# Double-buffering all eight gate and up weight chunks in the MoE, with a repacked SBUF scratch area and a shared early/late buffer

A Trainium2 kernel in raw Bass, reviewed for correctness before it was run.

## The reference

~~~python
import math
import jax, jax.numpy as jnp
from jax import lax
import numpy as np
D_MODEL = 1024
BATCH = 1
SEQ = 256
DEPTH = 2
N_A_LAYERS = DEPTH // 2
N_B_LAYERS = DEPTH - N_A_LAYERS
HGRN_HEADS = 8
HGRN_DK = D_MODEL // HGRN_HEADS
HGRN_DV = D_MODEL // HGRN_HEADS
HGRN_CHUNK = 64
DIFF_HEADS = 8
DIFF_DH = D_MODEL // (2 * DIFF_HEADS)
DIFF_DV = 2 * DIFF_DH
Q_BLOCK = 128
N_EXPERTS = 16
N_GROUPS = 4
EXPERTS_PER_GROUP = N_EXPERTS // N_GROUPS
TOP_K = 2
D_EXPERT = 512
MOE_BLOCK = 128
DEEPNORM_ALPHA = (2.0 * DEPTH) ** 0.25
DEEPNORM_BETA = (8.0 * DEPTH) ** -0.25
LN_EPS = 1e-5
RMS_EPS = 1e-6
kernel_name = "yoco_hgrn2_diffattn_grouped_moe"
def layer_norm(x, g, b):
    xf = x.astype(jnp.float32)
    mu = jnp.mean(xf, axis=-1, keepdims=True)
    var = jnp.mean(jnp.square(xf - mu), axis=-1, keepdims=True)
    return ((xf - mu) * lax.rsqrt(var + LN_EPS) * g + b).astype(x.dtype)
def rms_norm(xf, g):
    return xf * lax.rsqrt(jnp.mean(jnp.square(xf), axis=-1, keepdims=True) + RMS_EPS) * g
def hgrn2_mixer(x, w_in, lb, norm_g, w_out):
    B, S, _ = x.shape
    H, DK, DV, C = HGRN_HEADS, HGRN_DK, HGRN_DV, HGRN_CHUNK
    f32 = jnp.float32
    proj = jnp.einsum('bsd,de->bse', x, w_in)
    q, fl, v, g = jnp.split(proj, 4, axis=-1)
    f = lb + (1.0 - lb) * jax.nn.sigmoid(fl.astype(f32))
    log_f = jnp.log(f)
    k = 1.0 - f
    def to_chunks(t):
        return t.astype(f32).reshape(B, S // C, C, H, t.shape[-1] // H).transpose(1, 0, 3, 2, 4)
    causal = jnp.tril(jnp.ones((C, C), dtype=bool))
    def step(state, inp):
        qc, kc, vc, lfc = inp
        b = jnp.cumsum(lfc, axis=2)
        ref = b[:, :, C // 2 - 1:C // 2, :]
        scores = jnp.einsum('bhtd,bhsd->bhts', qc * jnp.exp(b - ref), kc * jnp.exp(ref - b))
        scores = jnp.where(causal, scores, 0.0)
        o = (jnp.einsum('bhts,bhsv->bhtv', scores, vc)
             + jnp.einsum('bhtd,bhdv->bhtv', qc * jnp.exp(b), state))
        b_last = b[:, :, -1:, :]
        new_state = (jnp.exp(b_last)[:, :, 0, :, None] * state
                     + jnp.einsum('bhsd,bhsv->bhdv', kc * jnp.exp(b_last - b), vc))
        return new_state, o
    state0 = jnp.zeros((B, H, DK, DV), f32)
    _, o = lax.scan(step, state0, (to_chunks(q), to_chunks(k), to_chunks(v), to_chunks(log_f)))
    o = o.transpose(1, 0, 3, 2, 4).reshape(B, S, H, DV)
    o = rms_norm(o, norm_g).reshape(B, S, H * DV) * jax.nn.sigmoid(g.astype(f32))
    return jnp.einsum('bse,ed->bsd', o.astype(x.dtype), w_out)
def shared_kv(x, kv_w):
    B, S, _ = x.shape
    kv = jnp.einsum('bsd,de->bse', x, kv_w)
    kpart, vpart = jnp.split(kv, [2 * DIFF_HEADS * DIFF_DH], axis=-1)
    k = kpart.reshape(B, S, DIFF_HEADS, 2, DIFF_DH).transpose(0, 2, 3, 1, 4)
    v = vpart.reshape(B, S, DIFF_HEADS, DIFF_DV).transpose(0, 2, 1, 3)
    return k, v
def diff_attention(x, k, v, w_q, lam, subln_g, w_out, lambda_init):
    B, S, _ = x.shape
    H, DH, DV = DIFF_HEADS, DIFF_DH, DIFF_DV
    NB = S // Q_BLOCK
    q = jnp.einsum('bsd,de->bse', x, w_q).reshape(B, S, H, 2, DH).transpose(0, 2, 3, 1, 4)
    q = q * (DH ** -0.5)
    lamf = lam.astype(jnp.float32)
    lam_val = (jnp.exp(jnp.sum(lamf[0] * lamf[1])) - jnp.exp(jnp.sum(lamf[2] * lamf[3]))
               + lambda_init)
    q_blocks = q.reshape(B, H, 2, NB, Q_BLOCK, DH).transpose(3, 0, 1, 2, 4, 5)
    kpos = jnp.arange(S)
    def attend(inp):
        qb, bi = inp
        qpos = bi * Q_BLOCK + jnp.arange(Q_BLOCK)
        s = jnp.einsum('bhcqd,bhckd->bhcqk', qb, k).astype(jnp.float32)
        s = jnp.where(kpos[None, :] <= qpos[:, None], s, -jnp.inf)
        p = jax.nn.softmax(s, axis=-1)
        a = p[:, :, 0] - lam_val * p[:, :, 1]
        return jnp.einsum('bhqk,bhkv->bhqv', a.astype(v.dtype), v)
    o = lax.map(attend, (q_blocks, jnp.arange(NB)))
    o = o.transpose(1, 0, 3, 2, 4).reshape(B, S, H, DV).astype(jnp.float32)
    o = rms_norm(o, subln_g) * (1.0 - lambda_init)
    return jnp.einsum('bse,ed->bsd', o.reshape(B, S, H * DV).astype(x.dtype), w_out)
def moe_ffn(x, router_w, router_b, w_gate, w_up, w_down):
    B, S, D = x.shape
    NB = S // MOE_BLOCK
    xb = x.reshape(B, NB, MOE_BLOCK, D).transpose(1, 0, 2, 3).reshape(NB, B * MOE_BLOCK, D)
    expert_group = jnp.arange(N_EXPERTS) // EXPERTS_PER_GROUP
    def block(xt):
        probs = jax.nn.softmax((xt @ router_w).astype(jnp.float32), axis=-1)
        sel = probs + router_b
        gscore = lax.top_k(sel.reshape(-1, N_GROUPS, EXPERTS_PER_GROUP), TOP_K)[0].sum(-1)
        gbest = jnp.argmax(gscore, axis=-1)
        in_group = expert_group[None, :] == gbest[:, None]
        _, idx = lax.top_k(jnp.where(in_group, sel, -jnp.inf), TOP_K)
        gates = jnp.take_along_axis(probs, idx, axis=-1)
        gates = gates / jnp.sum(gates, axis=-1, keepdims=True)
        comb = jnp.sum(jax.nn.one_hot(idx, N_EXPERTS, dtype=jnp.float32) * gates[..., None], axis=1)
        h = (jax.nn.silu(jnp.einsum('td,edf->tef', xt, w_gate))
             * jnp.einsum('td,edf->tef', xt, w_up))
        h = h * comb[:, :, None].astype(h.dtype)
        return jnp.einsum('tef,efd->td', h, w_down)
    y = lax.map(block, xb)
    return y.reshape(NB, B, MOE_BLOCK, D).transpose(1, 0, 2, 3).reshape(B, S, D)
def setup_inputs(seed: int = 0) -> dict:
    key = jax.random.key(seed)
    ks = jax.random.split(key, 20)
    D = D_MODEL
    nrm = jax.random.normal
    f32 = jnp.float32
    d_a = HGRN_HEADS * HGRN_DK
    d_bq = 2 * DIFF_HEADS * DIFF_DH
    d_bv = DIFF_HEADS * DIFF_DV
    return {
        "x": nrm(ks[0], (BATCH, SEQ, D), f32),
        "a_w_in": nrm(ks[1], (N_A_LAYERS, D, 4 * d_a), f32) * D ** -0.5,
        "a_lb": nrm(ks[2], (N_A_LAYERS + 1, d_a), f32) * 0.1,
        "a_norm_g": 1.0 + 0.02 * nrm(ks[3], (N_A_LAYERS, HGRN_HEADS, HGRN_DV), f32),
        "a_w_out": nrm(ks[4], (N_A_LAYERS, d_a, D), f32) * d_a ** -0.5 * DEEPNORM_BETA,
        "kv_w": nrm(ks[5], (D, d_bq + d_bv), f32) * D ** -0.5,
        "b_w_q": nrm(ks[6], (N_B_LAYERS, D, d_bq), f32) * D ** -0.5,
        "b_lam": nrm(ks[7], (N_B_LAYERS, 4, DIFF_DH), f32) * 0.1,
        "b_subln_g": 1.0 + 0.02 * nrm(ks[8], (N_B_LAYERS, DIFF_DV), f32),
        "b_w_out": nrm(ks[9], (N_B_LAYERS, d_bv, D), f32) * d_bv ** -0.5 * DEEPNORM_BETA,
        "ln1_g": 1.0 + 0.02 * nrm(ks[10], (DEPTH, D), f32),
        "ln1_b": 0.02 * nrm(ks[11], (DEPTH, D), f32),
        "ln2_g": 1.0 + 0.02 * nrm(ks[12], (DEPTH, D), f32),
        "ln2_b": 0.02 * nrm(ks[13], (DEPTH, D), f32),
        "router_w": nrm(ks[14], (D, N_EXPERTS), f32) * D ** -0.5,
        "router_b": 0.01 * nrm(ks[15], (N_EXPERTS,), f32),
        "moe_w_gate": nrm(ks[16], (DEPTH, N_EXPERTS, D, D_EXPERT), f32) * D ** -0.5,
        "moe_w_up": nrm(ks[17], (DEPTH, N_EXPERTS, D, D_EXPERT), f32) * D ** -0.5,
        "moe_w_down": nrm(ks[18], (DEPTH, N_EXPERTS, D_EXPERT, D), f32) * D_EXPERT ** -0.5 * DEEPNORM_BETA,
    }
def reference(x, a_w_in, a_lb, a_norm_g, a_w_out, kv_w, b_w_q, b_lam, b_subln_g, b_w_out,
              ln1_g, ln1_b, ln2_g, ln2_b, router_w, router_b, moe_w_gate, moe_w_up, moe_w_down):
    lb_all = jnp.cumsum(jax.nn.softmax(a_lb.astype(jnp.float32), axis=0), axis=0)
    k_sh, v_sh = None, None
    for l in range(DEPTH):
        if l < N_A_LAYERS:
            mix = hgrn2_mixer(x, a_w_in[l], lb_all[l], a_norm_g[l], a_w_out[l])
        else:
            if l == N_A_LAYERS:
                k_sh, v_sh = shared_kv(x, kv_w)
            j = l - N_A_LAYERS
            lambda_init = 0.8 - 0.6 * math.exp(-0.3 * l)
            mix = diff_attention(x, k_sh, v_sh, b_w_q[j], b_lam[j], b_subln_g[j], b_w_out[j],
                                 lambda_init)
        x = layer_norm(DEEPNORM_ALPHA * x + mix, ln1_g[l], ln1_b[l])
        ffn = moe_ffn(x, router_w, router_b, moe_w_gate[l], moe_w_up[l], moe_w_down[l])
        x = layer_norm(DEEPNORM_ALPHA * x + ffn, ln2_g[l], ln2_b[l])
    return x
_drawn_inputs = setup_inputs
def setup_inputs(seed=0):
    import zlib
    import numpy as np
    out = dict(_drawn_inputs(seed))
    spreads = {}
    factors = {'a_norm_g': 4.729, 'b_subln_g': 5.101}
    for name, (base, spread) in spreads.items():
        noise = np.random.default_rng([zlib.crc32(name.encode()), seed]).standard_normal(out[name].shape)
        drawn = base * np.exp(spread * noise) if base else spread * noise
        out[name] = __import__('jax').numpy.asarray(drawn.astype(out[name].dtype))
    for name, factor in factors.items():
        out[name] = (out[name] * factor).astype(out[name].dtype)
    return out
~~~

## The kernel before

This version passed the check below.

Parts that the change does not touch are left out, as marked.

~~~python
import itertools
import math
from contextlib import ExitStack
import concourse.bass as bass
from concourse import mybir
F32 = mybir.dt.float32
F32R = mybir.dt.float32r
BF16 = mybir.dt.bfloat16
I32 = mybir.dt.int32
ALU = mybir.AluOpType
ACT = mybir.ActivationFunctionType
AX = mybir.AxisListType
P = 128
D = 1024
T = 256
TT = T // P
KT = D // P
LAYERS = 2
HEADS = 8
CHUNK = 64
DH = 64
E = 16
GROUPS = 4
F = 512
FT = F // P
SLOTS = 64
PAIRS = E // 2
COLS = 512
CHUNK_SIZE = KT // 2 * COLS
SHARE = 32
ALPHA = (2.0 * LAYERS) ** 0.25
LAMBDA_INIT = 0.8 - 0.6 * math.exp(-0.3 * 1)
LN_EPS = 1e-5
RMS_EPS = 1e-6
BIG = 1e30
TINY = 1e-37
SCALE = DH ** -0.5
SMALL = 8 * 16
ROUTER = 7 * 16
LOG_EXP = "natural_log_exp_and_others"
(F0, F1, V0, V1, Q0, Q1, G0, G1, AO0, AO1, K0, BQ0, K1, BQ1, BV0, BV1, BO0, BO1) = range(18)
COLUMNS = (F0, F1, Q0, Q1, K0, BQ0, K1, BQ1)
PIECES = ([(n, part) for n in range(F0, G1 + 1) for part in range(2)]
          + [(AO0, 0), (AO1, 0), (AO0, 1), (AO1, 1)]
          + [(n, part) for n in range(K0, BV1 + 1) for part in range(2)]
          + [(BO0, 0), (BO1, 0), (BO0, 1), (BO1, 1)])
A_PIECES = PIECES.index((K0, 0))
HALF_K = KT // 2
RING = 12
CHUNKS = 12
HI = 3
SPARE = 4
TWICE = 7
LAST = COLS + 64
ROUNDS = 8
FIRST_CHUNK = (A_PIECES, len(PIECES))
GATE, UP, DOWN = range(3)
BANK_A, BANK_B, BANK_C, BANK_D = 4, 5, 6, 7
TURN_BANKS = (BANK_C, BANK_D, 0, 1)
def chunk_of(matrix, part, e):
    return 4 * matrix + 2 * part + e
def piece_slot(i):
    return i % RING
def chunk_slot(layer, c):
    return (FIRST_CHUNK[layer] + c) % RING
def build(nc, ins, out):
    ctx = ExitStack()
    with ctx:
        def sb(name, shape, dt=F32):
            return ctx.enter_context(nc.sbuf_tensor(name, shape, dt))
        def sem(name):
            return ctx.enter_context(nc.semaphore(name))
        with nc.sbuf_tensor("ring_lo0", [P, RING // 2, HALF_K, COLS], F32R) as ring_lo0, \
                nc.sbuf_tensor("ring_lo1", [P, RING // 2, HALF_K, COLS], F32R) as ring_lo1, \
                nc.sbuf_tensor("w_hi", [P, HI, HALF_K, COLS], F32R) as w_hi, \
                nc.sbuf_tensor("x_hi", [P, KT, T], F32R) as x_hi:
            pass
        weights = sb("weights", [P, RING + SPARE + 1, HALF_K, COLS])
        ring = weights[:, 0:RING, :, :]
        spare = weights[:, RING:RING + SPARE, :, :]
        last_place = weights[:, RING + SPARE, :, :]
        def low_part(i):
            half, slot_ = divmod(piece_slot(i), RING // 2)
            return (ring_lo0, ring_lo1)[half][:, slot_, :, :]
        K = 256
        with nc.sbuf_tensor("rounded", [P, 54 * K], F32R) as rounded:
            pass
        scratch = sb("scratch", [P, 54 * K])
        x = sb("x_sb", [P, TT, D])
        with nc.sbuf_tensor("x_lo", [P, KT, T], F32R) as x_lo:
            pass
        xT = sb("xT", [P, KT, T])
        ident = sb("ident", [P, P])
        causal = sb("causal", [P, P], I32)
        later = sb("later", [P, P], BF16)
        ones16 = sb("ones16", [P, P], BF16)
        ones = sb("ones", [P, P])
        zeros16 = sb("zeros16", [P, P], BF16)
        iota = sb("iota", [P, T])
        seg = sb("seg", [P, 2 * T])
        ident16 = sb("ident16", [P, P], BF16)
        ident_r = sb("ident_r", [P, P], F32R)
        amask = sb("amask", [P, P], BF16)
        margin = sb("margin", [P, 4, 4])
        both = sb("both", [P, TT * E], BF16)
        ROWS_IN = 25 + 8 * KT
        prow = sb("prow", [ROWS_IN, P])
        pcol = sb("pcol", [P, ROWS_IN])
        lb = sb("lb", [P, 2 * HEADS])
        ln1_col = sb("ln1_col", [P, 2, LAYERS, KT])
        lam_in = sb("lam_in", [P, 4, DH])
        lam = sb("lam", [P, 8])
        lam_p = sb("lam_p", [P, 2, DH])
        router = sb("router", [P, KT, E])
        scaled_router = sb("scaled_router", [P, KT, LAYERS, 2, E])
        router_sums = sb("router_sums", [P, LAYERS, 2, E])
        router_bias = sb("router_bias", [P, E])
        stats = sb("stats", [P, TT, 2, 6])
        mv = sb("mv", [P, TT, 2])
        rs = sb("rs", [P, 5, 2 * HEADS])
        ss = sb("ss", [P, 2 * HEADS])
        def at(place, *shape, parts=P, home=scratch):
            size = math.prod(shape)
            assert 0 <= place and place + size <= 54 * K
            ap = home[0:parts, place:place + size]
            names = "abc"[:len(shape)]
            if len(shape) == 1:
                return ap
            return ap.rearrange(f"p ({' '.join(names)}) -> p {' '.join(names)}", **dict(zip(names, shape)))
        v = last_place.rearrange("p k n -> p (k n)").rearrange("p (t n) -> p t n", t=TT)
        hb, hd, hk, hf = (at(8 * K * i, 4, 2 * T) for i in range(4))
        e2 = at(32 * K, 2, 2 * T)
        scm = at(36 * K, 2, 2 * T)
        o3 = at(40 * K, 3, D)
        o = o3[:, 0:TT, :]
        third = o3[:, 2, :].rearrange("p (a h n) -> p a h n", a=4, h=2)
        kbT, state = third[:, 0], third[:, 1]
        junk = at(52 * K, 2 * T)
        elast = sb("elast", [P, 4, 2, 2])
        iota_i = e2[:, 0, 0:T].bitcast(I32)
        ln2_gb = at(0, 2, D)
        g = at(8 * K, TT, D)
        y_hi = at(16 * K, KT, T, home=rounded)
        y_lo = at(24 * K, KT, T, home=rounded)
        kT = at(16 * K, KT, T)
        qT = at(24 * K, KT, T)
        s_ex = at(32 * K, 2, 2, 3 * P)
        TURNED = 6
        aT = [at(8 * K + 3 * P * i, 3, P) for i in range(TURNED - 1)] + [at(38 * K, 3, P)]
        amx = sb("amx", [P, 2, 4])
        asum = sb("asum", [P, HEADS, TT, 2])
        arec = sb("arec", [P, 2, TT, 2])
        floor = sb("floor", [P, TT, HEADS])
        rt = sb("rt", [P, 8, TT * E])
        fold = sb("fold", [P, E])
        rg = sb("rg", [P, 11, TT * E])
        round_e, round_c = (rg[0:1, row, 0:ROUNDS].bitcast(I32) for row in (2, 3))
        expert_f, before_f = rg[0:1, 4, 0:ROUNDS], rg[0:1, 5, 0:ROUNDS]
        versus = sb("versus", [P, TT * GROUPS, 4, 4])
        ended = versus[0:1, :, :, :].rearrange("p g a b -> p (g a b)").rearrange("p (r e) -> p r e", r=ROUNDS)
        slot = sb("slot", [P, TT, E])
        gate = sb("gate", [P, TT, E])
        slot_of = sb("slot_of", [P, TT, 4 * (PAIRS + 1)])
        gate_of = sb("gate_of", [P, TT, 4 * PAIRS])
        second_f = rg[:, 6, 0:PAIRS]
        second = sb("second", [1, PAIRS], I32)
        count_f = sb("count_f", [1, 4, E])
        rounds = sb("rounds", [1, 1], I32)
        xn = v
        LATE = (0, 46 * K)
        late = [at(first, HALF_K, COLS) for first in LATE] + [last_place]
        xr_lo = x_lo[:, :, :].rearrange("p k t -> p (k t)").rearrange("p (t n) -> p t n", t=TT)
        place = [8 * K]
        def carve(*shape, parts=P, home=scratch):
            ap = at(place[0], *shape, parts=parts, home=home)
            place[0] += math.prod(shape)
            return ap
        pick = carve(TT, 8, SHARE, home=rounded)
        pick_g = carve(TT, 4, SHARE)
        xe = carve(KT, 4 * SLOTS)
        silu = carve(F)
        lgT = silu[:, 0:T].rearrange("p (t n) -> p t n", t=TT)
        hid_place = place[0]
        hid = carve(F)
        hT = carve(FT, 2 * SLOTS)
        ln1_gb = at(place[0], 2, D)
        ys_hi = carve(D, home=rounded)
        ys_lo = carve(D, home=rounded)
        put = carve(T, home=rounded)
        gslot = sb("gslot", [P, 1])
        o_pick = carve(TT, 2, SLOTS, home=rounded)
        o_pick_g = carve(TT, 2, SLOTS)
        o_ys = at(place[0], COLS)
        o_xe = carve(KT, SLOTS)
        o_rows = at(hid_place, D)
        o_h, o_silu = hid[0:SLOTS, :], hid
        o_hT = at(hid_place + F, FT, SLOTS)
        o_put = at(hid_place + F + FT * SLOTS, T)
        o_gslot = sb("o_gslot", [P, 1])
        xr_hi = carve(TT, D, home=rounded)
        assert place[0] == 46 * K
        o_weights = [spare[:, c, :, :] for c in range(SPARE)] + late[1:]
        def o_weight(matrix, part):
            return o_weights[2 * matrix + part]
        ps = ctx.enter_context(nc.psum_tensor("ps", [P, 8, COLS], F32))
        x_in = [sem(f"x_in{half}") for half in range(2)]
        zeros_ready = sem("zeros_ready")
        w_first_in = sem("w_first_in")
        w_first = sem("w_first")
        small_in = sem("small_in")
        router_in = sem("router_in")
        ln_in = sem("ln_in")
        arrive = [sem(f"arrive{s}") for s in range(RING)]
        spare_in = [sem(f"spare_in{s}") for s in range(TWICE)]
        hi_ready = sem("hi_ready")
        lo_ready = sem("lo_ready")
        half_done = sem("half_done")
        proj_ready = sem("proj_ready")
        x_hi_ready = sem("x_hi_ready")
        x_hi_dve = sem("x_hi_dve")
        x_lo_ready = sem("x_lo_ready")
        out_sem = sem("out_sem")
        consts_ready = sem("consts_ready")
        pool_step = sem("pool_step")
        dve_step = sem("dve_step")
        act_step = sem("act_step")
# ... lines 227 to 357 left out
        def ln_col(i, bias, k):
            layer, which = divmod(i, 2)
            if which == 0:
                return ln1_col[:, bias, layer, k:k + 1]
            col = 25 + (2 * bias + layer) * KT + k
            return pcol[:, col:col + 1]
        def loads_before(slot_, piece, layers):
            count = sum(piece_slot(i) == slot_ for i in range(piece))
            for layer in range(layers):
                count += sum((PAIRS // 2 if c < TWICE else PAIRS) for c in range(CHUNKS) if chunk_slot(layer, c) == slot_)
            return count
        def piece_arrival(i):
            slot_ = piece_slot(i)
            return arrive[slot_], 16 * (loads_before(slot_, i, int(i >= A_PIECES)) + 1)
        def chunk_arrival(layer, two, odd, c):
            if c < TWICE and odd:
                return spare_in[c], 16 * two + 16 * (PAIRS // 2 * layer + 1)
            slot_ = chunk_slot(layer, c)
            before = 16 * (loads_before(slot_, FIRST_CHUNK[layer], layer) + 1)
            return arrive[slot_], 16 * two + before if c < TWICE else 32 * two + 16 * odd + before
        def chunk_place(layer, odd, c):
            if c < TWICE and odd:
                return spare[:, c, :, :] if c < SPARE else late[c - SPARE]
            return ring[:, chunk_slot(layer, c), :, :]
        def chunk_places(layer, odd, c):
            if odd and c == SPARE:
                return scratch, *LATE
            first, other = ((RING + min(i, SPARE) if odd and i < TWICE else chunk_slot(layer, i)) * CHUNK_SIZE
                            for i in (c, c + 1))
            return weights[:, :, :, :].rearrange("p s k n -> p (s k n)"), first, other
        def multiplied(i):
            n, part = PIECES[i]
            return (proj_ready, 2 * n + 2) if part else (half_done, n + 1)
        def chunk_read(number, matrix, part):
            if matrix == DOWN:
                return (yd_ps if part else down_half), number
            return (up_ps if matrix == UP else gate_ps), 2 * number - 1 + part
        GATHERS = PAIRS + 1
        def gathered(layer, two, odd):
            return GATHERS * layer + 2 * two + (3 if odd else 1)
        def picked(layer, two, odd):
            return (PAIRS // 2 + 1) * layer + two + (2 if odd else 1)
        def of_pair(ap, i):
            return ap.rearrange("p t (e i) -> p t e i", e=2)[:, :, :, i]
        def columns_of(odd):
            return slice(0, 2 * SLOTS) if odd else slice(2 * SLOTS, 4 * SLOTS)
        block = ctx.enter_context(nc.Block())
        @block.sync
        def _(sp):
            w_in, kv = ins["a_w_in"][0], ins["kv_w"]
            w_q, a_out, b_out = ins["b_w_q"][0], ins["a_w_out"][0], ins["b_w_out"][0]
            source = {F0: (w_in, D), F1: (w_in, D + COLS), V0: (w_in, 2 * D), V1: (w_in, 2 * D + COLS),
                      Q0: (w_in, 0), Q1: (w_in, COLS), G0: (w_in, 3 * D), G1: (w_in, 3 * D + COLS),
# ... lines 411 to 413 left out
            ROWS = HALF_K * P
            def load_piece(i):
# ... lines 416 to 422 left out
                sp.dma_start(ring[:, piece_slot(i), :, :], w).then_inc(arrive[piece_slot(i)], 16)
            def load_chunk(layer, index, odd, matrix, part, e):
                c = chunk_of(matrix, part, e)
                arrived = spare_in[c] if c < TWICE and odd else arrive[chunk_slot(layer, c)]
                w = experts[matrix]
                rows = w.shape[2] // 2
# ... lines 429 to 433 left out
            def load_overflow(layer):
                sp.wait_ge(slots_ready, layer + 1)
                count = sp.value_load(rounds[0:1, 0:1], min_val=1, max_val=ROUNDS)
                with sp.If(count > 1):
                    sp.wait_ge(yd_ps, PAIRS * (layer + 1))
                    with sp.Fori(1, count, 1) as r:
                        e = sp.value_load(round_e[0:1, bass.ds(r - 1, 1)], min_val=0, max_val=E - 1)
                        sp.wait_ge(o_free, done)
# ... lines 442 to 449 left out
            def load_small():
                sp.dma_start(prow[0:16, :], ins["a_lb"].rearrange("l (h d) -> (l h) d", d=P)).then_inc(small_in, 16)
                sp.dma_start(prow[16:24, :], ins["a_norm_g"][0]).then_inc(small_in, 16)
                sp.dma_start(prow[24:25, :], ins["b_subln_g"]).then_inc(small_in, 16)
                for i, name in enumerate(("ln2_g", "ln2_b")):
                    first = 25 + 2 * KT * i
                    sp.dma_start(prow[first:first + 2 * KT, :], ins[name].rearrange("l (k d) -> (l k) d", d=P)
                                 ).then_inc(small_in, 16)
                for i, name in enumerate(("ln1_g", "ln1_b")):
                    first = 25 + 4 * KT + 2 * KT * i
                    sp.dma_start(prow[first:first + 2 * KT, :], ins[name].rearrange("l (k d) -> (l k) d", d=P)
                                 ).then_inc(small_in, 16)
                sp.dma_start(lam_in[:, :, :].rearrange("p a d -> p (a d)"),
                             ins["b_lam"].rearrange("l a d -> l (a d)").broadcast_to([P, 4 * DH])).then_inc(small_in, 16)
            def load_router():
                for a in range(2):
# ... lines 466 to 473 left out
                             ).then_inc(router_in, 16)
            for i in range(A_PIECES):
                if i < 2:
                    cols = slice(i * COLS, (i + 1) * COLS)
                    sp.dma_start(x[:, :, cols], ins["x"][0, :, cols].rearrange("(t p) n -> p t n", p=P)).then_inc(x_in[i], 16)
                if i >= RING:
                    sp.wait_ge(*multiplied(i - RING))
                load_piece(i)
                if i == 4:
                    load_small()
                if i == 8:
                    load_router()
            def load_part(layer, index, odd, matrix, part, es, pairs):
                sp.wait_ge(*chunk_read(PAIRS * layer + pairs, matrix, part))
                for e in es:
                    load_chunk(layer, index, odd, matrix, part, e)
            def load_step(layer, p, odd, order):
                for matrix, part, es in order:
                    if chunk_of(matrix, part, es[0]) < TWICE:
                        load_part(layer, p + 1, 1 - odd, matrix, part, es, p)
                    else:
                        load_part(layer, p, odd, matrix, part, es, p)
            BOTH = (0, 1)
            NEXT_GATES = ((GATE, 0, BOTH), (GATE, 1, BOTH))
            NEXT_UPS = ((UP, 0, BOTH), (UP, 1, (0,)))
            LAST_UP = ((UP, 1, (1,)),)
            DOWNS = ((DOWN, 0, BOTH), (DOWN, 1, BOTH))
            for layer in range(LAYERS):
                last = (A_PIECES, len(PIECES))[layer]
                for c in range(CHUNKS):
                    matrix, rest = divmod(c, 4)
                    part, e = divmod(rest, 2)
                    sp.wait_ge(*multiplied(last - RING + c))
                    load_chunk(layer, 0, 0, matrix, part, e)
                    if c == 7:
                        load_chunk(layer, 1, 1, GATE, 1, 1)
                    if c == 8:
                        if layer:
                            sp.wait_ge(x_affine, 2)
                        load_chunk(layer, 1, 1, UP, 0, 0)
                    if c > 8:
                        load_chunk(layer, 1, 1, GATE, *divmod((last - RING + c) % HI, 2))
                    if c == 10:
                        load_chunk(layer, 1, 1, UP, 0, 1)
                for j, name in enumerate(("ln1_g", "ln1_b")):
                    row = ins[name][layer:layer + 1, :]
                    sp.dma_start(ln1_gb[:, j, :], row.broadcast_to([P, D])).then_inc(ln_in, 16)
                for p in range(1, PAIRS):
                    if p == 1:
                        load_step(layer, p, p % 2, NEXT_GATES[0:1])
                        sp.wait_ge(xe_ps, GATHERS * layer + 1)
                        sp.wait_ge(xr_ready, 2 * layer + 2)
                        load_chunk(layer, 1, 1, UP, 1, 0)
                        order = NEXT_GATES[1:] + NEXT_UPS + LAST_UP + DOWNS
                    elif p < 3:
                        order = NEXT_GATES + NEXT_UPS + LAST_UP + DOWNS
                    elif p < 5:
                        order = LAST_UP + NEXT_GATES + DOWNS + NEXT_UPS
                    elif p < PAIRS - 1:
                        order = LAST_UP + DOWNS + NEXT_GATES + NEXT_UPS
                    else:
                        order = LAST_UP + DOWNS
                    load_step(layer, p, p % 2, order)
                def load_ln():
                    for j, name in enumerate(("ln2_g", "ln2_b")):
                        row = ins[name][layer:layer + 1, :]
                        sp.dma_start(ln2_gb[:, j, :], row.broadcast_to([P, D])).then_inc(ln_in, 16)
                if layer == 0:
                    for i in range(A_PIECES, len(PIECES)):
                        c = i - A_PIECES
                        matrix, rest = divmod(c, 4)
                        if c < CHUNKS:
                            sp.wait_ge(*chunk_read(PAIRS - (c < TWICE), matrix, rest // 2))
                        else:
                            sp.wait_ge(*multiplied(i - RING))
                        load_piece(i)
                        if c == 7:
                            load_ln()
                        if c == CHUNKS - 1:
                            load_overflow(layer)
                else:
                    sp.wait_ge(*chunk_read(PAIRS * LAYERS, UP, 1))
                    load_ln()
                    load_overflow(layer)
            sp.wait_ge(x_final, 1)
            sp.dma_start(out[0, 0:P, :], x[:, 0, :]).then_inc(out_sem, 16)
            for cols, finished_by in ((slice(0, LAST), (x_final, 2)), (slice(LAST, D), (x_final_pool, 1))):
                sp.wait_ge(*finished_by)
                sp.dma_start(out[0, P:2 * P, cols], x[:, 1, cols]).then_inc(out_sem, 16)
            sp.wait_ge(out_sem, 16 * 3)
        @block.gpsimd
        def _(pool):
            steps = [0]
            def step(instr):
                steps[0] += 1
                instr.then_inc(pool_step, 1)
                pool.wait_ge(pool_step, steps[0])
            step(pool.memset(ones[:, :], 1.0))
            pool.affine_select(out=ident[:, :], in_=ones[:, :], compare_op=ALU.is_equal, fill=0.0,
                               base=0, pattern=[[-1, P]], channel_multiplier=1).then_inc(consts_ready, 1)
            pool.wait_ge(consts_ready, 1)
            step(pool.memset(ones16[:, :], 1.0))
# ... lines 576 to 578 left out
            step(pool.affine_select(out=causal[:, :], in_=causal[:, :], compare_op=ALU.is_ge, fill=0.0,
                                    base=0, pattern=[[1, P]], channel_multiplier=-1))
            step(pool.memset(seg[:, :], 1.0))
            pool.memset(seg[:, :].rearrange("p (c n) -> p c n", n=CHUNK)[:, :, 0:1], 0.0).then_inc(consts_ready, 1)
            step(pool.tensor_copy(ident16[:, :], ident[:, :]))
            step(pool.memset(amask[:, :], 0.0))
# ... lines 585 to 597 left out
            for layer in range(LAYERS):
                for bias in range(2):
                    first = 25 + 4 * KT + (2 * bias + layer) * KT
                    pool.tensor_tensor(scaled_router[:, :, layer, bias, :], router[:, :, :],
                                       pcol[:, first:first + KT].unsqueeze(2).to_broadcast([P, KT, E]),
                                       ALU.mult).then_inc(scaled_ready, 1)
            for hp in range(4):
# ... lines 605 to 624 left out
            for layer in range(LAYERS):
                def weigh(two, odd):
# ... lines 627 to 629 left out
                    quarters = slice(0, 4) if odd else slice(4, 8)
                    pool.tensor_tensor(pick_g[:, :, :, :], pick[:, :, quarters, :].bitcast(F32),
                                       gate_of[:, :, bass.ds(4 * i, 4)].unsqueeze(3).to_broadcast([P, TT, 4, SHARE]),
                                       ALU.mult).then_inc(pickg_ready, 1)
                def weigh_first():
                    pool.wait_ge(put_ps, PAIRS * layer + 1)
                    pool.wait_ge(pick_ready, picked(layer, 0, 0))
                    pool.tensor_tensor(pick_g.rearrange("p t (e h) s -> p t e (h s)", e=2),
                                       pick[:, :, 4:8, :].bitcast(F32).rearrange("p t (e h) s -> p t e (h s)", e=2),
                                       of_pair(gate, 0).unsqueeze(3).to_broadcast([P, TT, 2, SLOTS]),
# ... lines 640 to 646 left out
                pool.wait_ge(gates_ready, layer + 1)
                with pool.Fori(0, PAIRS // 2 - 1, 1) as two:
                    weigh(two, 1)
                    weigh(two + 1, 0)
                weigh(PAIRS // 2 - 1, 1)
                pool.wait_ge(ht_ps, PAIRS * (layer + 1))
                step(pool.tensor_copy(xr_hi, x[:, :, :]))
                pool.tensor_tensor(xr_lo, x[:, :, :], xr_hi.bitcast(F32), ALU.subtract).then_inc(xs_ready, 1)
                if layer == 0:
                    pool.wait_ge(tp_ready, 4 * 2 + 4)
# ... lines 657 to 664 left out
        def _(act):
# ... lines 666 to 826 left out
            def moe(layer):
                def overflow():
                    count = act.value_load(rounds[0:1, 0:1], min_val=1, max_val=ROUNDS)
                    with act.If(count > 1):
                        with act.Fori(1, count, 1):
                            act.wait_ge(orows_c_ps, done)
                            nc.scalar.activation(by_k(o_rows[:, 0:COLS]), from_rows(ps[:, BANK_C, :]),
                                                 ACT.Copy).then_inc(orows_act, 1)
                            act.wait_ge(oxc_ps, done)
                            for k in range(HALF_K):
                                last = nc.scalar.activation(o_xe[:, k, :], ps[:, BANK_C, k * P:k * P + SLOTS],
                                                            ACT.Copy, scale=1.0 / ALPHA)
                            last.then_inc(oxe_act, 1)
# ... lines 840 to 849 left out
                            act.wait_ge(ogslot_ready, done)
                            nc.scalar.activation(o_ys[0:SLOTS, :], ps[0:SLOTS, BANK_A, :], ACT.Copy,
                                                 scale=o_gslot[0:SLOTS, 0:1]).then_inc(oys_act, 1)
                            act.reg_add(done, done, 1)
# ... lines 854 to 864 left out
                act.wait_ge(x_done[1], 2 * layer + 2)
                nc.scalar.activation(xr_hi.rearrange("p t n -> p (t n)"), xn.rearrange("p t n -> p (t n)"),
                                     ACT.Copy).then_inc(xr_ready, 1)
                nc.scalar.preload_act_table(ACT.Silu)
                def experts(two, odd):
                    i = 2 * two + odd
                    pair = PAIRS * layer + i
                    act.wait_ge(gate_ps, 2 * pair + 2)
                    nc.scalar.activation(silu[:, :], ps[:, BANK_A, :], ACT.Silu).then_inc(silu_ready, 1)
                    if not odd:
                        take_xe(xe_ps, gathered(layer, two, 0) + 1, BANK_C, (0, 1), slice(0, 4 * SLOTS))
# ... lines 876 to 880 left out
                    act.wait_ge(put_ps, pair + 2)
                    nc.scalar.activation(silu[:, 0:T], ps[:, BANK_B if odd else BANK_A, 0:T], ACT.Copy,
                                         accum_out=gslot[:, 0:1]).then_inc(gslot_ready, 1)
                    for part, bank, ready in ((0, BANK_C, yc_ps), (1, BANK_D, yd_ps)):
# ... lines 885 to 888 left out
                        nc.scalar.activation(ys_hi[:, part * COLS:(part + 1) * COLS], ps[:, bank, :], ACT.Copy,
                                             scale=gslot[:, 0:1]).then_inc(ys_act, 1)
                with act.Fori(0, PAIRS // 2, 1) as two:
                    experts(two, 0)
                    experts(two, 1)
# ... lines 894 to 996 left out
        def _(dve):
            V = nc.vector
# ... lines 999 to 1098 left out
            for i in range(2):
                step(V.tensor_tensor(lam_p[:, i, :], lam_in[:, 2 * i, :], lam_in[:, 2 * i + 1, :], ALU.mult))
                V.reduce_sum(lam[:, i:i + 1], lam_p[:, i, :], axis=AX.X).then_inc(lam_sum_ready, 1)
            dve.wait_ge(pcol_ready, 1)
            step(V.tensor_copy(pcol[:, :], ps[:, 0, 0:ROWS_IN]))
            a0, a1 = pcol[:, 0:8], pcol[:, 8:16]
            step(V.tensor_tensor(rs[:, 0, 0:8], a0, a1, ALU.max))
# ... lines 1106 to 1128 left out
            def decay_sums(hp):
                dve.wait_ge(lf_ready, hp + 1)
                dve.wait_ge(consts_ready, 4)
                b = hb[:, hp, :]
                step(V.tensor_tensor_scan(b, seg[:, :], b, 0.0, ALU.mult, ALU.add))
                bc = chunks_of(b)
                V.tensor_tensor(chunks_of(hd[:, hp, :]), bc,
# ... lines 1136 to 1236 left out
            V.reduce_sum(router_sums[:, :, :, :].rearrange("p l b e -> p (l b e)"),
                         ps[:, 2, :].rearrange("p (k n) -> p n k", k=KT), axis=AX.X).then_inc(sums_ready, 1)
            low(18)
            rms(1, 1, 4)
# ... lines 1241 to 1250 left out
            def pick_two(pair):
                V.tensor_tensor(pick[:, :, :, :],
                                iota[:, 0:SHARE].unsqueeze(1).unsqueeze(1).to_broadcast([P, TT, 8, SHARE]),
                                slot_of[:, :, bass.ds(4 * pair, 8)].unsqueeze(3).to_broadcast([P, TT, 8, SHARE]),
                                ALU.is_equal).then_inc(pick_ready, 1)
            def share_out():
# ... lines 1257 to 1260 left out
                by = [rt[:, 6 + j, 0:TT * PAIRS].rearrange("p (t i) -> p t i", t=TT) for j in range(2)]
                V.scalar_tensor_tensor(by[0], slot[:, :, seconds], -float(SHARE), slot[:, :, firsts], ALU.add, ALU.subtract)
                step(V.tensor_tensor(by[1], gate[:, :, seconds], gate[:, :, firsts], ALU.subtract))
                V.tensor_copy(quarter(slot_of, 1), slot[:, :, firsts])
                V.tensor_copy(quarter(slot_of, 2), slot[:, :, seconds])
                V.tensor_tensor(by[0], by[0], shared, ALU.mult)
                V.tensor_scalar(quarter(slot_of, 3), slot[:, :, seconds], -float(SHARE), None, ALU.add)
                step(V.tensor_tensor(by[1], by[1], shared, ALU.mult))
                V.scalar_tensor_tensor(quarter(slot_of, 0), slot[:, :, firsts], -float(SHARE), by[0], ALU.add, ALU.add)
                V.tensor_tensor(quarter(gate_of, 0), gate[:, :, firsts], by[1], ALU.add)
                step(V.scalar_tensor_tensor(slot[:, :, seconds], shared, -float(SHARE), slot[:, :, seconds], ALU.mult, ALU.add))
                V.tensor_copy(quarter(gate_of, 1), gate[:, :, firsts])
                V.tensor_copy(quarter(gate_of, 2), gate[:, :, seconds])
                V.tensor_copy(quarter(gate_of, 3), gate[:, :, seconds]).then_inc(gates_ready, 1)
            def route(layer):
                N = TT * E
# ... lines 1277 to 1300 left out
                NG = TT * GROUPS
                four = sel.rearrange("p (g e) -> p g e", e=4)
                other, this = (four.unsqueeze(axis).to_broadcast([P, NG, 4, 4]) for axis in (2, 3))
                step(V.tensor_tensor(versus[:, :, :, :], other, this, ALU.subtract))
                step(V.tensor_tensor(versus[:, :, :, :], versus[:, :, :, :],
                                     margin[:, :, :].unsqueeze(1).to_broadcast([P, NG, 4, 4]), ALU.is_gt))
# ... lines 1307 to 1310 left out
                sums = gs.rearrange("p (t g) -> p t g", t=TT)
                other, this = (sums.unsqueeze(axis).to_broadcast([P, TT, GROUPS, GROUPS]) for axis in (2, 3))
                step(V.tensor_tensor(versus[:, 0:TT, :, :], other, this, ALU.subtract))
                step(V.tensor_tensor(versus[:, 0:TT, :, :], versus[:, 0:TT, :, :],
                                     margin[:, :, :].unsqueeze(1).to_broadcast([P, TT, GROUPS, GROUPS]), ALU.is_gt))
# ... lines 1316 to 1330 left out
                step(V.tensor_scalar(second_f[:, 1:PAIRS], ps[:, BANK_B, N + PAIRS + 1:N + E], float(SLOTS), None, ALU.is_gt))
                step(V.scalar_tensor_tensor(second_f[:, 1:PAIRS], ps[:, BANK_B, N + 1:N + PAIRS], SHARE + 0.5,
                                            second_f[:, 1:PAIRS], ALU.is_lt, ALU.mult))
                V.tensor_copy(second[0:1, 1:PAIRS], second_f[0:1, 1:PAIRS])
                V.tensor_copy(count_f[0:1, 0, 0:PAIRS], ps[0:1, BANK_B, N:N + PAIRS])
                step(V.scalar_tensor_tensor(count_f[0:1, 0, PAIRS:E], second_f[0:1, 0:PAIRS], -float(SHARE),
                                            ps[0:1, BANK_B, N + PAIRS:N + E], ALU.mult, ALU.add))
                step(V.tensor_scalar(count_f[0:1, 1, :], count_f[0:1, 0, :], float(SLOTS), None, ALU.is_gt))
# ... lines 1339 to 1349 left out
                step(V.reduce_max(before_f, ended, axis=AX.X))
                step(V.tensor_scalar(expert_f, expert_f, float(E - 1), None, ALU.min))
                V.tensor_copy(round_e, expert_f)
                V.tensor_tensor(round_c, nth, before_f, ALU.subtract).then_inc(slots_ready, 1)
                dve.wait_ge(slots_ready, layer + 1)
            def moe(layer):
                def overflow():
                    count = dve.value_load(rounds[0:1, 0:1], min_val=1, max_val=ROUNDS)
                    with dve.If(count > 1):
                        with dve.Fori(1, count, 1) as r:
                            e = dve.value_load(round_e[0:1, bass.ds(r - 1, 1)], min_val=0, max_val=E - 1)
# ... lines 1361 to 1396 left out
                dve.wait_ge(xr_ready, 2 * layer + 1)
                V.tensor_tensor(xr_lo, xn, xr_hi.bitcast(F32), ALU.subtract).then_inc(xr_ready, 1)
                share_out()
                def experts(two, odd):
# ... lines 1401 to 1525 left out
        def _(pe):
# ... lines 1527 to 1665 left out
            pe.wait_ge(small_in, SMALL)
            nc.tensor.transpose(ps[:, 0, 0:ROWS_IN], prow[:, :], ident[0:ROWS_IN, 0:ROWS_IN]).then_inc(pcol_ready, 1)
            for i in range(3, 11):
                piece(i)
# ... lines 1670 to 1698 left out
            def moe(layer):
# ... lines 1700 to 1724 left out
                N = TT * E
# ... lines 1726 to 2004 left out
def kernel(**inputs):
# ... lines 2006 to 2011 left out
    for name, a in inputs.items():
        a = _np.ascontiguousarray(a)
        arrays[f"in_{name}"] = a
        aps[name] = nc.dram_tensor(f"in_{name}", a.shape, _mybir.dt.from_np(a.dtype), kind="ExternalInput").ap()
    out = nc.dram_tensor("out", (1, T, D), _mybir.dt.float32, kind="ExternalOutput").ap()
# ... lines 2017 to 2020 left out
~~~

## The change

The change gives the last up-projection chunk its own second place, so every gate and up chunk of an odd expert pair can be loaded while the previous pair still computes, and the separate `LAST_UP` loads disappear. Room comes from moving `silu`, `pick_g` and `put` into a new `early` tensor. That tensor also holds `seg`, `lam_in`, `lam_p` and `prow`, which are needed only near the start. The overflow buffers move inside `xe`, and `xr_hi` moves down to free 38K–46K. A `tail` view spanning `last_place` and `scratch` lets a dynamic offset choose between the two late chunks.

~~~diff
--- before.py
+++ after.py
@@ -49,9 +49,9 @@
 RING = 12
 CHUNKS = 12
 HI = 3
 SPARE = 4
-TWICE = 7
+TWICE = 8
 LAST = COLS + 64
 ROUNDS = 8
 FIRST_CHUNK = (A_PIECES, len(PIECES))
 GATE, UP, DOWN = range(3)
@@ -74,16 +74,19 @@
                 nc.sbuf_tensor("ring_lo1", [P, RING // 2, HALF_K, COLS], F32R) as ring_lo1, \
                 nc.sbuf_tensor("w_hi", [P, HI, HALF_K, COLS], F32R) as w_hi, \
                 nc.sbuf_tensor("x_hi", [P, KT, T], F32R) as x_hi:
             pass
+        K = 256
+        with nc.sbuf_tensor("before_tail", [P, (RING + SPARE) * CHUNK_SIZE], F32R), \
+                nc.sbuf_tensor("tail", [P, CHUNK_SIZE + 54 * K], F32) as tail:
+            pass
         weights = sb("weights", [P, RING + SPARE + 1, HALF_K, COLS])
         ring = weights[:, 0:RING, :, :]
         spare = weights[:, RING:RING + SPARE, :, :]
         last_place = weights[:, RING + SPARE, :, :]
         def low_part(i):
             half, slot_ = divmod(piece_slot(i), RING // 2)
             return (ring_lo0, ring_lo1)[half][:, slot_, :, :]
-        K = 256
         with nc.sbuf_tensor("rounded", [P, 54 * K], F32R) as rounded:
             pass
         scratch = sb("scratch", [P, 54 * K])
         x = sb("x_sb", [P, TT, D])
@@ -96,22 +99,25 @@
         ones16 = sb("ones16", [P, P], BF16)
         ones = sb("ones", [P, P])
         zeros16 = sb("zeros16", [P, P], BF16)
         iota = sb("iota", [P, T])
-        seg = sb("seg", [P, 2 * T])
+        with nc.sbuf_tensor("early_r", [P, 4 * K], F32R) as early_r:
+            pass
+        early = sb("early", [P, 4 * K])
+        seg = early[:, 0:2 * T]
         ident16 = sb("ident16", [P, P], BF16)
         ident_r = sb("ident_r", [P, P], F32R)
         amask = sb("amask", [P, P], BF16)
         margin = sb("margin", [P, 4, 4])
         both = sb("both", [P, TT * E], BF16)
         ROWS_IN = 25 + 8 * KT
-        prow = sb("prow", [ROWS_IN, P])
+        prow = early[0:ROWS_IN, 3 * K + P:4 * K]
         pcol = sb("pcol", [P, ROWS_IN])
         lb = sb("lb", [P, 2 * HEADS])
         ln1_col = sb("ln1_col", [P, 2, LAYERS, KT])
-        lam_in = sb("lam_in", [P, 4, DH])
+        lam_in = early[:, 2 * K:3 * K].rearrange("p (a d) -> p a d", a=4)
         lam = sb("lam", [P, 8])
-        lam_p = sb("lam_p", [P, 2, DH])
+        lam_p = early[:, 3 * K:3 * K + P].rearrange("p (a d) -> p a d", a=2)
         router = sb("router", [P, KT, E])
         scaled_router = sb("scaled_router", [P, KT, LAYERS, 2, E])
         router_sums = sb("router_sums", [P, LAYERS, 2, E])
         router_bias = sb("router_bias", [P, E])
@@ -166,41 +172,42 @@
         second = sb("second", [1, PAIRS], I32)
         count_f = sb("count_f", [1, 4, E])
         rounds = sb("rounds", [1, 1], I32)
         xn = v
-        LATE = (0, 46 * K)
-        late = [at(first, HALF_K, COLS) for first in LATE] + [last_place]
+        LATE = (0, 46 * K, last_place, 38 * K)
+        late = [first if first is last_place else at(first, HALF_K, COLS) for first in LATE]
         xr_lo = x_lo[:, :, :].rearrange("p k t -> p (k t)").rearrange("p (t n) -> p t n", t=TT)
         place = [8 * K]
         def carve(*shape, parts=P, home=scratch):
             ap = at(place[0], *shape, parts=parts, home=home)
             place[0] += math.prod(shape)
             return ap
         pick = carve(TT, 8, SHARE, home=rounded)
-        pick_g = carve(TT, 4, SHARE)
+        pick_g = early[:, 2 * K:3 * K].rearrange("p (t q s) -> p t q s", t=TT, q=4)
+        put = early_r[:, 3 * K:4 * K]
+        xe_place = place[0]
         xe = carve(KT, 4 * SLOTS)
-        silu = carve(F)
+        silu = early[:, 0:F]
         lgT = silu[:, 0:T].rearrange("p (t n) -> p t n", t=TT)
         hid_place = place[0]
         hid = carve(F)
         hT = carve(FT, 2 * SLOTS)
         ln1_gb = at(place[0], 2, D)
         ys_hi = carve(D, home=rounded)
         ys_lo = carve(D, home=rounded)
-        put = carve(T, home=rounded)
+        xr_hi = carve(TT, D, home=rounded)
+        assert place[0] == 38 * K
         gslot = sb("gslot", [P, 1])
-        o_pick = carve(TT, 2, SLOTS, home=rounded)
-        o_pick_g = carve(TT, 2, SLOTS)
-        o_ys = at(place[0], COLS)
-        o_xe = carve(KT, SLOTS)
+        o_pick = at(xe_place, TT, 2, SLOTS, home=rounded)
+        o_pick_g = at(xe_place + K, TT, 2, SLOTS)
+        o_ys = at(xe_place + 2 * K, COLS)
+        o_xe = at(xe_place + 2 * K, KT, SLOTS)
         o_rows = at(hid_place, D)
         o_h, o_silu = hid[0:SLOTS, :], hid
         o_hT = at(hid_place + F, FT, SLOTS)
         o_put = at(hid_place + F + FT * SLOTS, T)
         o_gslot = sb("o_gslot", [P, 1])
-        xr_hi = carve(TT, D, home=rounded)
-        assert place[0] == 46 * K
-        o_weights = [spare[:, c, :, :] for c in range(SPARE)] + late[1:]
+        o_weights = [spare[:, c, :, :] for c in range(SPARE)] + late[1:3]
         def o_weight(matrix, part):
             return o_weights[2 * matrix + part]
         ps = ctx.enter_context(nc.psum_tensor("ps", [P, 8, COLS], F32))
         x_in = [sem(f"x_in{half}") for half in range(2)]
@@ -379,12 +386,11 @@
             if c < TWICE and odd:
                 return spare[:, c, :, :] if c < SPARE else late[c - SPARE]
             return ring[:, chunk_slot(layer, c), :, :]
         def chunk_places(layer, odd, c):
-            if odd and c == SPARE:
-                return scratch, *LATE
-            first, other = ((RING + min(i, SPARE) if odd and i < TWICE else chunk_slot(layer, i)) * CHUNK_SIZE
-                            for i in (c, c + 1))
+            if odd and SPARE <= c < TWICE:
+                return tail, *(0 if first is last_place else CHUNK_SIZE + first for first in LATE[c - SPARE:c - SPARE + 2])
+            first, other = ((RING + i if odd and i < TWICE else chunk_slot(layer, i)) * CHUNK_SIZE for i in (c, c + 1))
             return weights[:, :, :, :].rearrange("p s k n -> p (s k n)"), first, other
         def multiplied(i):
             n, part = PIECES[i]
             return (proj_ready, 2 * n + 2) if part else (half_done, n + 1)
@@ -494,10 +500,9 @@
                     else:
                         load_part(layer, p, odd, matrix, part, es, p)
             BOTH = (0, 1)
             NEXT_GATES = ((GATE, 0, BOTH), (GATE, 1, BOTH))
-            NEXT_UPS = ((UP, 0, BOTH), (UP, 1, (0,)))
-            LAST_UP = ((UP, 1, (1,)),)
+            NEXT_UPS = ((UP, 0, BOTH), (UP, 1, BOTH))
             DOWNS = ((DOWN, 0, BOTH), (DOWN, 1, BOTH))
             for layer in range(LAYERS):
                 last = (A_PIECES, len(PIECES))[layer]
                 for c in range(CHUNKS):
@@ -514,8 +519,9 @@
                     if c > 8:
                         load_chunk(layer, 1, 1, GATE, *divmod((last - RING + c) % HI, 2))
                     if c == 10:
                         load_chunk(layer, 1, 1, UP, 0, 1)
+                        load_chunk(layer, 1, 1, UP, 1, 1)
                 for j, name in enumerate(("ln1_g", "ln1_b")):
                     row = ins[name][layer:layer + 1, :]
                     sp.dma_start(ln1_gb[:, j, :], row.broadcast_to([P, D])).then_inc(ln_in, 16)
                 for p in range(1, PAIRS):
@@ -523,17 +529,17 @@
                         load_step(layer, p, p % 2, NEXT_GATES[0:1])
                         sp.wait_ge(xe_ps, GATHERS * layer + 1)
                         sp.wait_ge(xr_ready, 2 * layer + 2)
                         load_chunk(layer, 1, 1, UP, 1, 0)
-                        order = NEXT_GATES[1:] + NEXT_UPS + LAST_UP + DOWNS
+                        order = NEXT_GATES[1:] + NEXT_UPS + DOWNS
                     elif p < 3:
-                        order = NEXT_GATES + NEXT_UPS + LAST_UP + DOWNS
+                        order = NEXT_GATES + NEXT_UPS + DOWNS
                     elif p < 5:
-                        order = LAST_UP + NEXT_GATES + DOWNS + NEXT_UPS
+                        order = NEXT_GATES + DOWNS + NEXT_UPS
                     elif p < PAIRS - 1:
-                        order = LAST_UP + DOWNS + NEXT_GATES + NEXT_UPS
+                        order = DOWNS + NEXT_GATES + NEXT_UPS
                     else:
-                        order = LAST_UP + DOWNS
+                        order = DOWNS
                     load_step(layer, p, p % 2, order)
                 def load_ln():
                     for j, name in enumerate(("ln2_g", "ln2_b")):
                         row = ins[name][layer:layer + 1, :]
@@ -547,8 +553,9 @@
                         else:
                             sp.wait_ge(*multiplied(i - RING))
                         load_piece(i)
                         if c == 7:
+                            sp.wait_ge(*chunk_read(PAIRS, UP, 1))
                             load_ln()
                         if c == CHUNKS - 1:
                             load_overflow(layer)
                 else:
~~~

## The check

The check is the build for the chip, then a run in the instruction-level simulator with its race detector on. The run must end, and the outputs must be finite and agree with the reference within bounds. The ways it can end:

A. it passes
B. a data race: two accesses to the same memory (SBUF, PSUM or DRAM) that nothing orders, a PSUM bank conflict among them
C. a semaphore race: a wait that different increments can meet, or an increment or clear that is not ordered with a wait and can change what the wait sees
D. deadlock or hang: instructions wait on each other for ever, whether the build finds the cycle, the simulator stops, or the run times out
E. NaN or inf turns up in an output or on the way
F. wrong values: finite, but they differ from the reference by more than the check allows
G. a read of memory that was never written or still holds another tile's data, or an access out of bounds
H. the build refuses the kernel: no space, an operand or instruction that the hardware rules do not allow, or a check of the builder such as low-precision accumulation
I. the chip stops the program with an error

## The review, before the run

Offsets below are in units of K = 256 floats; one chunk is 8K.

**Packing.**
- `pick` is 8–10, `xe` 10–18, `hid` 18–20, `hT` 20–22.
- `ys_hi`/`ys_lo` (and `ln1_gb`) are 22–30 and `xr_hi` is 30–38, so `assert place[0] == 38 * K` holds.
- The late chunks sit at 0–8, 46–54, `last_place` and 38–46, disjoint from all of these.
- `early` is 4K: `silu` 0–2, `pick_g` 2–3, `put` 3–4. It replaces `seg`, `prow`, `lam_in` and `lam_p`, also 4 KiB per partition, so SBUF use does not grow.

**`tail` address.** `before_tail` is 16 chunks and `weights` is 17 with `scratch` next, so `tail` starts at `last_place` and column `CHUNK_SIZE` is scratch 0. For c=4 `chunk_places` gives 8K and 54K; for c=6 it gives 0 and 46K. Both are right, and the last end, 62K, is exactly the width of `tail`.

**First load of odd chunk 7 (38–46).** It overlaps `scm[:,1]`, most of `o`, and in layer 1 `aT[5]`.
- It is issued at c=10 after `multiplied(last - RING + c)`: piece 18 (AO0, part 1), `proj_ready >= 18`, in layer 0, and piece 34 (BO0, part 1), `proj_ready >= 34`, in layer 1.
- That product contracts over all heads for both token tiles, so `o` has been transposed and `scm`/`aT` consumed.
- The old (UP,0,1) load already overwrote part of `o` at this point.

**Later loads of chunk 7.** Pair p+1 reuses the place of pair p−1. `load_part` waits `up_ps >= 2*(8*layer+p)`, which says pair p−1 finished up part 1.

**Semaphore counts.**
- `spare_in` grows to 8.
- Odd chunk 7 is loaded for pairs 1, 3, 5 and 7, four times per layer, matching `16*two + 16*(4*layer+1)`.
- Even chunk 7 is loaded for pairs 0, 2, 4 and 6; `loads_before` counts `PAIRS // 2` for c < 8.
- Pair 1 gets 3; 4; 2, 0, 1; 5; 7; and 6 at p=1. All eight are covered.

**Layer change.** Piece 27 takes ring slot 3 after `up_ps >= 14`, correct because that slot now last served pair 6. `ln2_gb` covers late[0], still read by pair 7. The added `sp.wait_ge(*chunk_read(PAIRS, UP, 1))` restores `up_ps >= 16` before `load_ln()`.

**Deadlock.** Step p waits on pair p−1's reads, step 1 also on `xe_ps` and `xr_ready`, and earlier steps or the prologue supplied every chunk that pair needs. Dropping `LAST_UP` removes waits.

**Moved MoE buffers.**
- `ln1_gb` now covers the end of `y_hi`. It loads after c=11, `proj_ready` 20 or 36, when AO1/BO1 has read all of `y_hi` and `y_lo`.
- `xr_hi` covers the end of `y_lo`/`qT`, plus `e2` and `scm`, or `s_ex`. ACT writes it after `x_done`, downstream of the output projection.
- In layer 1, `qT` and `s_ex` overwrite `xr_hi` only after projections that follow the layer-0 residual matmuls on PE.

**`early` reuse.**
- `seg` is read by the decay scans, whose results feed the mixer before `lgT` or `silu` is written.
- `lam_in` is read by DVE long before the `pick_ready` that Pool awaits for `pick_g`.
- `prow` is read by the PE transpose before `pcol_ready`.
- The old handles become APs, which are sliced the same way as `ring`.

**Overflow.** `o_pick`, `o_pick_g`, `o_ys` and `o_xe` now lie in `xe`. They are used after the pair loop, whose last down products follow every `xe` read on PE. `late[1:3]` keeps the two overflow weight places.

**Numerics.** Arithmetic and dtypes are unchanged; `put` is still float32r through `early_r`.

**Least trust.** The odd chunk-7 prefetch over `o` and `scm` deserves the least trust. It would race if an omitted line touched 38K–46K after AO0 or BO0. The omitted PE code using `chunk_places` comes next; its old callers already handled two different bases and arbitrary differences.

Chances: A 86%, B 6%, C 1%, D 1%, E 1%, F 2%, G 1%, H 2%, I 0%.

Forecast: A

## The result

The version read memory that it had not written, or went out of bounds.

~~~text
RuntimeError: Attempt to read data for sbuf tensor tail (id: 11) accessed memory that's potentially conflicting with
  - scratch (line 70, 
~~~

## The repair

A later version passed the same check. Against the failing version:

~~~diff
--- before.py
+++ after.py
@@ -167,20 +167,20 @@
         slot = sb("slot", [P, TT, E])
         gate = sb("gate", [P, TT, E])
         slot_of = sb("slot_of", [P, TT, 4 * (PAIRS + 1)])
         gate_of = sb("gate_of", [P, TT, 4 * PAIRS])
         second_f = rg[:, 6, 0:PAIRS]
         second = sb("second", [1, PAIRS], I32)
         count_f = sb("count_f", [1, 4, E])
         rounds = sb("rounds", [1, 1], I32)
         xn = v
-        LATE = (0, 46 * K, last_place, 38 * K)
-        late = [first if first is last_place else at(first, HALF_K, COLS) for first in LATE]
+        LATE = (CHUNK_SIZE, CHUNK_SIZE + 46 * K, 0, CHUNK_SIZE + 38 * K)
+        late = [tail[:, first:first + CHUNK_SIZE].rearrange("p (k n) -> p k n", k=HALF_K) for first in LATE]
         xr_lo = x_lo[:, :, :].rearrange("p k t -> p (k t)").rearrange("p (t n) -> p t n", t=TT)
         place = [8 * K]
         def carve(*shape, parts=P, home=scratch):
             ap = at(place[0], *shape, parts=parts, home=home)
             place[0] += math.prod(shape)
             return ap
         pick = carve(TT, 8, SHARE, home=rounded)
         pick_g = early[:, 2 * K:3 * K].rearrange("p (t q s) -> p t q s", t=TT, q=4)
         put = early_r[:, 3 * K:4 * K]
@@ -382,19 +382,19 @@
             slot_ = chunk_slot(layer, c)
             before = 16 * (loads_before(slot_, FIRST_CHUNK[layer], layer) + 1)
             return arrive[slot_], 16 * two + before if c < TWICE else 32 * two + 16 * odd + before
         def chunk_place(layer, odd, c):
             if c < TWICE and odd:
                 return spare[:, c, :, :] if c < SPARE else late[c - SPARE]
             return ring[:, chunk_slot(layer, c), :, :]
         def chunk_places(layer, odd, c):
             if odd and SPARE <= c < TWICE:
-                return tail, *(0 if first is last_place else CHUNK_SIZE + first for first in LATE[c - SPARE:c - SPARE + 2])
+                return tail, *LATE[c - SPARE:c - SPARE + 2]
             first, other = ((RING + i if odd and i < TWICE else chunk_slot(layer, i)) * CHUNK_SIZE for i in (c, c + 1))
             return weights[:, :, :, :].rearrange("p s k n -> p (s k n)"), first, other
         def multiplied(i):
             n, part = PIECES[i]
             return (proj_ready, 2 * n + 2) if part else (half_done, n + 1)
         def chunk_read(number, matrix, part):
             if matrix == DOWN:
                 return (yd_ps if part else down_half), number
             return (up_ps if matrix == UP else gate_ps), 2 * number - 1 + part
~~~

## Which parts matter

Each of these was run through the same check:

- only the part of the repair at lines 176 to 177 (from `LATE = (0, 46 * K, last_place, 38 * K)`) of the failing version: was refused by the build ("IndexError: For AP AP { tensor: Py(0x7f9646e425c0), offset: Int(0), ap: BoxedI64Pairs([[15872, 128], [1, 15872]]), const_val: None, runtime_checks: RuntimeChecks(None), dep_tracking_offset: None }, index DynSlice(start=RuntimeValue(val=BinaryOp(left=RuntimeValue(val=BinaryOp(left=RuntimeValue(val=RegisterHandle(name="PE_tmp_load_second_3871", engine=PE), min_val=0, max_val=1, guaranteed_mod_val=0, out_of_modulus=1), right=RuntimeValue(val=11776, min_val=11776, max_val=11776, guaranteed_mod_val=0, out_of_modulus=11776), op=mult), min_val=0, max_val=11776,")

## Why

**The fault.** `tail` is a second handle on bytes that `weights` and `scratch` also cover. Its `with` block allocates it after `before_tail`, which is 16 chunks wide, and then frees it. `weights` (17 chunks) and `scratch` (54K) are laid over the same addresses, so column 0 of `tail` is `last_place` and column `CHUNK_SIZE` is the start of `scratch`.

In the failing version, `chunk_places` hands out `tail` for reads of odd chunks 4 to 7 with a run-time place: `return tail, *(0 if first is last_place else CHUNK_SIZE + first ...)`. The places that get filled are named by `late = [first if first is last_place else at(first, HALF_K, COLS) for first in LATE]`. There `at` defaults to `home=scratch`, and `last_place` is a slice of `weights`. `chunk_place` hands out those views for odd chunks 4 to 7. The body of `load_chunk` that issues the copy is left out, but `late` is the only visible source of these places.

In the printed code nothing writes through `tail`. So the chunk data lands in bytes that belong to `scratch` (three places) and `weights` (one), and a read then claims them as `tail`. The simulator refuses this read of bytes that belong to another tensor: `Attempt to read data for sbuf tensor tail (id: 11) accessed memory that's potentially conflicting with` `- scratch`.

The version before did not meet this. Its `chunk_places` returned `scratch, *LATE`, and its first two `late` views were `scratch` views, so writer and reader used one handle. The new pairing of `last_place` with 38K, across two tensors, is what called for a view over both.

**The repair.** `late` becomes `tail[:, first:first + CHUNK_SIZE]`, so the late chunks are loaded through the handle that reads them. That line is the one that bears on the error.

The other edited lines only rebase the numbers. `LATE` now holds offsets inside `tail`: 8K, 54K, 0, 46K. `chunk_places` therefore drops its own `CHUNK_SIZE +`. The places are unchanged: chunk 4 still reads at 8K or 54K, chunk 6 at 0 or 46K.

The partial run shows the two hunks belong together. With `LATE` rebased and `chunk_places` left alone, no entry `is last_place`, so `CHUNK_SIZE` is added once too often. Chunk 4 then gets 16K and 8K + 54K = 62K. With K = 256 the step between them is 46K = 11776, the figure in the `IndexError`. 62K is 15872, the whole width of `tail`, so the chunk starts past the end. Chunk 6 has the same step, 8K to 54K, but ends exactly at 62K. The second hunk alone was not run.

**Cure or silence.** The physical bytes, the waits and the order are the same before and after the repair. It makes ownership agree with use and mends no ordering or arithmetic fault.

**Not settled.** The message is cut off, so it does not show whether `weights` was listed too, nor which chunk's read raised it. The PE code that issues the read is left out.

## On a chip

Probably harmless on a chip. The SBUF page of the Trainium skill says an engine operand is a start address with steps and counts, so a handle's name does not reach the hardware, and by the code's arithmetic both handles name the same bytes. No run on a chip is shown.

## The review in hindsight

The step that stopped short is the one on the `tail` address: "Both are right, and the last end, 62K, is exactly the width of `tail`." The offsets were right, but the step assumed that equal addresses make two handles interchangeable. It never asked which handle had last written the bytes.

The printed code showed it. `late` is built with `at(first, HALF_K, COLS)`, whose default is `home=scratch`, or is `last_place` from `weights`, while `chunk_places` returns `tail`. Outside its declaration `tail` appears nowhere else, so it was a tensor with a reader and no visible writer. The old `return scratch, *LATE` matched its writer. Elsewhere the kernel re-reads aliased data through the handle that was written, as in `pick[:, :, quarters, :].bitcast(F32)` and `xr_hi.bitcast(F32)`.

The closing remark on `chunk_places` weighed only the bases and differences, and the review gave G 1%. The packing arithmetic and the count of the new prefetch loads fit the repaired version, which kept those addresses and waits and passed.

## What to carry to other kernels

When a change adds a second handle over memory that already has one, list for each handle who writes through it and who reads through it. As this run shows, this simulator can refuse a read through one handle of bytes that were written through another, even when every address is right. If one run-time offset must span two tensors, build the load destinations from the same spanning view as the reads, and rebase every place that adds an offset in the same edit.
